# FF1 weight prefetch: a second buffer for the A22 weight block, earlier loads, and reordered Pool, ACT and store work around jobs 1 and REST + 1

A Trainium2 kernel in raw Bass, reviewed for correctness before it was run.

## The reference

~~~python
import jax, jax.numpy as jnp
from jax import lax
import numpy as np
D_MODEL = 1024
BATCH = 1
SEQ = 1024
DEPTH = 1
DEC_BATCH = 1
DEC_SEQ = 512
PAST_LEN = 128
MIX_WIDTH = D_MODEL
HEAD_DIM = 64
D_FOURIER = MIX_WIDTH // 2
D_LRU = MIX_WIDTH - D_FOURIER
N_FOURIER_HEADS = D_FOURIER // HEAD_DIM
N_LRU_HEADS = D_LRU // HEAD_DIM
D_IN = D_FOURIER + 2 * D_LRU
CONV_WIDTH = 4
CONV_PAD_LEFT = 2
CONV_PAD_RIGHT = CONV_WIDTH - 1 - CONV_PAD_LEFT
LRU_C = 8.0
D_FF = 4 * D_MODEL
N_MOD = 6
EPS = 1e-6
kernel_name = "hybrid_fnet_rglru_adaln_encoder"
def rms_norm(x, g):
    xf = x.astype(jnp.float32)
    y = xf * lax.rsqrt(jnp.mean(xf * xf, axis=-1, keepdims=True) + EPS)
    return (y * g.astype(jnp.float32)).astype(x.dtype)
def fourier_mixer(u, w_f):
    b, s, _ = u.shape
    uh = u.reshape(b, s, N_FOURIER_HEADS, HEAD_DIM).astype(jnp.float32)
    f = jnp.fft.fft2(uh, axes=(1, 3), norm="ortho").real.astype(u.dtype)
    y = jnp.einsum("bshd,hde->bshe", f, w_f)
    return y.reshape(b, s, D_FOURIER)
def centred_depthwise_conv(u, w, bias):
    s = u.shape[1]
    up = jnp.pad(u, ((0, 0), (CONV_PAD_LEFT, CONV_PAD_RIGHT), (0, 0)))
    out = bias
    for k in range(CONV_WIDTH):
        out = out + up[:, k:k + s, :] * w[k]
    return out
def _lru_combine(e1, e2):
    a1, b1 = e1
    a2, b2 = e2
    return a1 * a2, a2 * b1 + b2
def rglru_direction(x, w_r, b_r, w_i, b_i, lam, reverse):
    b, s, _ = x.shape
    xh = x.reshape(b, s, N_LRU_HEADS, HEAD_DIM)
    r = jax.nn.sigmoid(jnp.einsum("bshd,hde->bshe", xh, w_r) + b_r).reshape(b, s, D_LRU)
    i = jax.nn.sigmoid(jnp.einsum("bshd,hde->bshe", xh, w_i) + b_i).reshape(b, s, D_LRU)
    log_a = -LRU_C * r * jax.nn.softplus(-lam)
    a = jnp.exp(log_a)
    mult = jnp.sqrt(jnp.maximum(-jnp.expm1(2.0 * log_a), 0.0))
    bx = mult * (i * x)
    _, h = lax.associative_scan(_lru_combine, (a, bx), axis=1, reverse=reverse)
    return h
def bidirectional_rglru(u, w_rg, b_rg, w_ig, b_ig, lam):
    uf = u.astype(jnp.float32)
    w_rg = w_rg.astype(jnp.float32); b_rg = b_rg.astype(jnp.float32)
    w_ig = w_ig.astype(jnp.float32); b_ig = b_ig.astype(jnp.float32)
    lam = lam.astype(jnp.float32)
    h_fwd = rglru_direction(uf, w_rg[0], b_rg[0], w_ig[0], b_ig[0], lam[0], reverse=False)
    h_bwd = rglru_direction(uf, w_rg[1], b_rg[1], w_ig[1], b_ig[1], lam[1], reverse=True)
    return (h_fwd + h_bwd).astype(u.dtype)
def encoder_layer(x, c, g_mix, g_mlp, w_mod, b_mod, w_in, w_fourier, conv_w, conv_b,
                  w_rgate, b_rgate, w_igate, b_igate, lru_lambda, w_out, w_ff1, w_ff2):
    mod = jax.nn.silu(c.astype(jnp.float32)) @ w_mod.astype(jnp.float32) + b_mod.astype(jnp.float32)
    mod = mod.astype(x.dtype)[:, None, :]
    shift1, scale1, gate1, shift2, scale2, gate2 = jnp.split(mod, N_MOD, axis=-1)
    h = rms_norm(x, g_mix) * (1.0 + scale1) + shift1
    z = h @ w_in
    u_f = z[..., :D_FOURIER]
    u_r = z[..., D_FOURIER:D_FOURIER + D_LRU]
    u_g = z[..., D_FOURIER + D_LRU:]
    y_f = fourier_mixer(u_f, w_fourier)
    u_c = centred_depthwise_conv(u_r, conv_w, conv_b)
    y_r = bidirectional_rglru(u_c, w_rgate, b_rgate, w_igate, b_igate, lru_lambda) * jax.nn.gelu(u_g)
    mix = jnp.concatenate([y_f, y_r], axis=-1) @ w_out
    x = x + gate1 * mix
    h = rms_norm(x, g_mlp) * (1.0 + scale2) + shift2
    ff = jnp.square(jax.nn.relu(h @ w_ff1)) @ w_ff2
    return x + gate2 * ff
def trunk(x, c, g_mix, g_mlp, w_mod, b_mod, w_in, w_fourier, conv_w, conv_b,
          w_rgate, b_rgate, w_igate, b_igate, lru_lambda, w_out, w_ff1, w_ff2, g_final):
    for l in range(DEPTH):
        x = encoder_layer(x, c, g_mix[l], g_mlp[l], w_mod[l], b_mod[l], w_in[l], w_fourier[l],
                          conv_w[l], conv_b[l], w_rgate[l], b_rgate[l], w_igate[l], b_igate[l],
                          lru_lambda[l], w_out[l], w_ff1[l], w_ff2[l])
    return rms_norm(x, g_final)
def setup_inputs(seed: int = 0) -> dict:
    key = jax.random.key(seed)
    ks = jax.random.split(key, 24)
    f32 = jnp.float32
    nrm = lambda k, shape, scale: (jax.random.normal(k, shape, f32) * scale).astype(f32)
    a0 = jax.random.uniform(ks[18], (DEPTH, 2, D_LRU), f32, 0.9, 0.999)
    return {
        "x_prompt": nrm(ks[0], (BATCH, SEQ, D_MODEL), 1.0),
        "x_sample": nrm(ks[1], (DEC_BATCH, DEC_SEQ, D_MODEL), 1.0),
        "c_prompt": nrm(ks[2], (BATCH, D_MODEL), 1.0),
        "c_sample": nrm(ks[3], (DEC_BATCH, D_MODEL), 1.0),
        "g_mix": 1.0 + nrm(ks[4], (DEPTH, D_MODEL), 0.02),
        "g_mlp": 1.0 + nrm(ks[5], (DEPTH, D_MODEL), 0.02),
        "w_mod": nrm(ks[6], (DEPTH, D_MODEL, N_MOD * D_MODEL), 0.5 * D_MODEL ** -0.5),
        "b_mod": nrm(ks[7], (DEPTH, N_MOD * D_MODEL), 0.02),
        "w_in": nrm(ks[8], (DEPTH, D_MODEL, D_IN), D_MODEL ** -0.5),
        "w_fourier": nrm(ks[9], (DEPTH, N_FOURIER_HEADS, HEAD_DIM, HEAD_DIM), HEAD_DIM ** -0.5),
        "conv_w": nrm(ks[10], (DEPTH, CONV_WIDTH, D_LRU), 0.5),
        "conv_b": nrm(ks[11], (DEPTH, D_LRU), 0.02),
        "w_rgate": nrm(ks[12], (DEPTH, 2, N_LRU_HEADS, HEAD_DIM, HEAD_DIM), HEAD_DIM ** -0.5),
        "b_rgate": nrm(ks[13], (DEPTH, 2, N_LRU_HEADS, HEAD_DIM), 0.02),
        "w_igate": nrm(ks[14], (DEPTH, 2, N_LRU_HEADS, HEAD_DIM, HEAD_DIM), HEAD_DIM ** -0.5),
        "b_igate": nrm(ks[15], (DEPTH, 2, N_LRU_HEADS, HEAD_DIM), 0.02),
        "lru_lambda": jnp.log(a0) - jnp.log1p(-a0),
        "w_out": nrm(ks[16], (DEPTH, MIX_WIDTH, D_MODEL), MIX_WIDTH ** -0.5),
        "w_ff1": nrm(ks[17], (DEPTH, D_MODEL, D_FF), D_MODEL ** -0.5),
        "w_ff2": nrm(ks[19], (DEPTH, D_FF, D_MODEL), D_FF ** -0.5),
        "g_final": 1.0 + nrm(ks[20], (D_MODEL,), 0.02),
    }
def reference(x_prompt, x_sample, c_prompt, c_sample, g_mix, g_mlp, w_mod, b_mod, w_in,
              w_fourier, conv_w, conv_b, w_rgate, b_rgate, w_igate, b_igate, lru_lambda,
              w_out, w_ff1, w_ff2, g_final):
    y_prompt = trunk(x_prompt, c_prompt, g_mix, g_mlp, w_mod, b_mod, w_in, w_fourier, conv_w,
                     conv_b, w_rgate, b_rgate, w_igate, b_igate, lru_lambda, w_out, w_ff1,
                     w_ff2, g_final)
    y_sample = trunk(x_sample, c_sample, g_mix, g_mlp, w_mod, b_mod, w_in, w_fourier, conv_w,
                     conv_b, w_rgate, b_rgate, w_igate, b_igate, lru_lambda, w_out, w_ff1,
                     w_ff2, g_final)
    return (y_prompt, y_sample)
_drawn_inputs = setup_inputs
def setup_inputs(seed=0):
    import zlib
    import numpy as np
    out = dict(_drawn_inputs(seed))
    spreads = {}
    factors = {'g_mix': 8.0,
     'g_mlp': 18.057,
     'conv_b': 3.863,
     'b_rgate': 23.038,
     'b_igate': 8.0,
     'g_final': 8.049}
    for name, (base, spread) in spreads.items():
        noise = np.random.default_rng([zlib.crc32(name.encode()), seed]).standard_normal(out[name].shape)
        drawn = base * np.exp(spread * noise) if base else spread * noise
        out[name] = __import__('jax').numpy.asarray(drawn.astype(out[name].dtype))
    for name, factor in factors.items():
        out[name] = (out[name] * factor).astype(out[name].dtype)
    return out
~~~

## The kernel before

This version passed the check below.

Parts that the change does not touch are left out, as marked.

~~~python
from contextlib import ExitStack
import numpy as np
import concourse.bass as bass
from concourse import mybir
F32 = mybir.dt.float32
F32R = mybir.dt.float32r
ALU = mybir.AluOpType
ACT = mybir.ActivationFunctionType
AX = mybir.AxisListType
P = 128
CH = 512
SEQS = (1024, 512)
OFFS = (0, 1024)
T = sum(SEQS)
NCH = T // CH
SEQ_OF = (0, 0, 1)
D = 1024
KD = D // P
DF = 512
FT = DF // P
HEAD = 64
DFF = 4096
FB = 128
NB = DFF // FB
JB = FB // P
EPS = 1e-6
LRU_C = 8.0
NMOD = 6
NTILE = 3 * FT
ORDER = (0, 2, 1)
QC = CH // 2
HTOK = T // 2
NPAIR = NB // 2
GF = 4
REST = 4
JOBS = [(0, 0, CH)] + [(p, 0, HTOK) for p in range(1, NPAIR)]
JOBS.insert(REST + 1, (0, CH, HTOK))
NJ = len(JOBS)
A11, A12, A21, A22 = range(4)
P1, P5, P6, P2, P7, P3, P4 = range(7)
U2, C11, B11, C22, B22, C12, B12, T1, T3, T2, T4 = range(1, 12)
HI_ORDER = ((P1, P2, P3, P5, P6, P7, P4), (P1, P5, P6, P2, P3, P7, P4))
S_B11, S_T2, S_T3, S_T4, S_B21, S_T1, S_B22 = range(7)
NHID = 11
NSTEP = 7 * NPAIR // GF
SUM1, SUM2 = 4, 5
W2_PARTS = ((A11,), (A21, A22, A11), (A11, A21), (A22,), (A12,), (SUM1,), (A12, SUM2))
W2_ADDS = (0, 2, 1, 0, 0, 0, 1)
RAWS = 6
W2_OUT = ((0, 0), (0, 1), (1, 1), (1, 0), (0, 0), (1, 1), (0, 1))
DD = (2, 3, 0, 1)
LAST_ORDER = (3, 5, 0, 2, 4, 1)
NPOOL, NSMALL = 3, 2
SUM_AT = ({P5: 1, P6: 2, P7: 3, P4: 4}, {P5: 1, P6: 2, P4: 3, P7: 4})
BANKS = (((0, 0, CH),), ((0, CH, QC), (1, CH, QC)), ((1, 0, CH),), ((2, 0, CH),), ((2, CH, QC), (3, CH, QC)),
         ((3, 0, CH),))
BANK_ORDER = (3, 4, 5, 0, 1, 2)
NU = len(BANK_ORDER)
UNITS_OF = (2, 3, 5, 6)
TILES = [FT + j // 2 if j % 2 == 0 else 2 * FT + j // 2 for j in range(2 * FT)] + list(range(FT))
PADL, PADR = 2, 1
UPAD = (0, PADL + SEQS[0] + PADR)
UPADW = UPAD[1] + PADL + SEQS[1] + PADR
QS = CH // 2
NE, TC = QS + 1, QS + 2
TABW = 2 * (TC + 3 * QS)
EO_BANKS = ((3, 4), (6, 7))
PQ_BANKS = ((0, 1, 2), (6, 5, 0), (0, 1, 2), (0, 1, 2))
V_C = 0
V_BMOD = V_C + 2 * KD
V_GMIX = V_BMOD + NMOD * KD
V_GMLP = V_GMIX + KD
V_GFIN = V_GMLP + KD
V_CONVW = V_GFIN + KD
V_CONVB = V_CONVW + 4 * FT
V_BR = V_CONVB + FT
V_BI = V_BR + 2 * FT
V_LAM = V_BI + 2 * FT
NV = V_LAM + 2 * FT
SHIFT1, SCALE1, GATE1, SHIFT2, SCALE2, GATE2 = range(NMOD)
def build_encoder(nc, vec_d, xT_d, w_mod_d, w_mod1_d, w_in_d, w_gate_d, w_four_d, w_out_d, w_ff1_d, w_ff2_d,
                  dft_head_d, dft_seq_d, yT_d):
    ctx = ExitStack()
    def sem(name):
        return ctx.enter_context(nc.semaphore(name))
# ... lines 86 to 111 left out
    QT = 4 * T
    HALF = FT * QT
# ... lines 114 to 165 left out
    NQ = 4
    QF = D // NQ
# ... lines 168 to 172 left out
    HT = T // 2
    HOFF = (0, SEQS[0] // 2)
# ... lines 175 to 208 left out
    WO_ORDER = (0, 1, 2, 8, 9, 10, 3, 11, 6, 7, 12, 13, 4, 5, 14, 15)
# ... lines 210 to 225 left out
    t1_at, t2_at, t12_at, t4_at = X0, X0 + 32768, X0 + 16384, W0 + 24576
    t1_s, t1_lo, t1_hi = (place(n, [P, FT, CH], dt, t1_at + o) for n, dt, o in (
        ("t1_s", F32, 0), ("t1_lo", F32R, 0), ("t1_hi", F32R, 8192)))
    t2_s, t2_lo, t2_hi = (place(n, [P, FT, CH], dt, t2_at + o) for n, dt, o in (
        ("t2_s", F32, 0), ("t2_lo", F32R, 0), ("t2_hi", F32R, 8192)))
    t12_s, t12_lo, t12_hi = (place(n, [P, FT, CH], dt, t12_at + o) for n, dt, o in (
        ("t12_s", F32, 0), ("t12_lo", F32R, 0), ("t12_hi", F32R, 8192)))
    t4_s, t4_lo, t4_hi = (place(n, [P, FT, CH], dt, t4_at + o) for n, dt, o in (
        ("t4_s", F32, 0), ("t4_lo", F32R, 0), ("t4_hi", F32R, 8192)))
    t4b_s, t4b_lo, t4b_hi = (place(n, [P, FT, QC], dt, t4_at + 16384 + o) for n, dt, o in (
        ("t4b_s", F32, 0), ("t4b_lo", F32R, 0), ("t4b_hi", F32R, 4096)))
    def token_operand(i, part):
        if part == 0:
            return ((h2_f[:, 0], hi2_f[:, 0], lo2_f[:, 0]), (t1_s[:], t1_hi[:], t1_lo[:]),
                    (t2_s[:], t2_hi[:], t2_lo[:]), (h2_r[:, 0], hi2_r[:, 0], lo2_r[:, 0]),
                    (h2_f[:, 2], hi2_f[:, 2], lo2_f[:, 2]), (h2_r[:, 2], hi2_r[:, 2], lo2_r[:, 2]),
                    (t4_s[:], t4_hi[:], t4_lo[:]))[i]
        a, b = slice(0, QC), slice(QC, CH)
        return ((h2_f[:, 1, :, a], hi2_f[:, 1, :, a], lo2_f[:, 1, :, a]),
                (t12_s[:, :, a], t12_hi[:, :, a], t12_lo[:, :, a]),
                (t12_s[:, :, b], t12_hi[:, :, b], t12_lo[:, :, b]),
                (h2_r[:, 1, :, a], hi2_r[:, 1, :, a], lo2_r[:, 1, :, a]),
                (h2_f[:, 1, :, b], hi2_f[:, 1, :, b], lo2_f[:, 1, :, b]),
                (h2_r[:, 1, :, b], hi2_r[:, 1, :, b], lo2_r[:, 1, :, b]),
                (t4b_s[:], t4b_hi[:], t4b_lo[:]))[i]
    def hi_count(i, part):
        return 7 * part + HI_ORDER[part].index(i) + 1
    w1_raw = [place(f"w1_raw{b}", [P, FT * P], F32, W0 + 2048 * b) for b in range(4)]
    w1_hi = [place(f"w1_hi{i}", [P, FT * P], F32R, W0 + 8192 + 4096 * i) for i in range(4)]
    w1_lo = [place(f"w1_lo{i}", [P, FT * P], F32R, W0 + 10240 + 4096 * i) for i in range(4)]
    w1_s = [place(f"w1_s{i}", [P, FT * P], F32, W0 + 10240 + 4096 * i) for i in range(4)]
    w1_s2 = place("w1_s2", [P, FT * P], F32, W0 + 49152)
    hid_at = W0 + 51200
    def hid_tile(j, q):
        if j == S_T4:
            return hid[S_B11]
        return hid[S_T4] if j == S_B11 and q else hid[j]
    hid = [place(f"hid{j}", [P, HTOK], F32, hid_at + 3072 * o) for j, o in enumerate((0, 5, 1, 6, 3, 4, 2))]
    assert t4_at + 24576 <= W0 + 49152 and hid_at + 7 * 3072 <= nc.sbuf_usable_end
    w2_raw = [place(f"w2_raw{i}", [P, GF, CH], F32, A0 + o) for i, o in enumerate((
        0, 16384, 40960, 65536, 8192, 122880))]
    w2_hi = [place(f"w2_hi{i}", [P, GF, CH], F32R, A0 + o) for i, o in enumerate((24576, 32768))]
    w2_lo = [place(f"w2_lo{i}", [P, GF, CH], F32R, A0 + o) for i, o in enumerate((49152, 57344))]
    hin_at = (A0 + 98304, A0 + 73728, A0 + 110592)
    hin = [place(f"hin{i}", [P, GF, HTOK], F32, o) for i, o in enumerate(hin_at)]
    hin_lo = [place(f"hin_lo{i}", [P, GF, HTOK], F32R, o) for i, o in enumerate(hin_at)]
    hin_hi = [place(f"hin_hi{i}", [P, GF, HTOK], F32R, o) for i, o in enumerate((
        A0 + 131072, A0 + 86016, hid_at))]
    x2 = place("x2", [P, KD, T], F32, W0)
    fin_acc = place("fin_acc", [P, HTOK], F32, hid_at + 12288)
    fin_sq = [place(f"fin_sq{i}", [P, HTOK], F32, hid_at + 12288 + 3072 * (i + 1)) for i in range(2)]
    fin_b = place("fin_b", [P, 4, QC], F32, hin_at[1])
    fin_r = place("fin_r", [P, CH], F32, hin_at[1] + 4096)
    fin_s = place("fin_s", [P, QC], F32, hin_at[1] + 6144)
    fin_diag = place("fin_diag", [P, HTOK], F32, hid_at + 12288 + 9216)
    assert hid_at + 24576 <= nc.sbuf_usable_end
    x_mid = nc.dram_tensor("x_mid", (P, NCH, KD, CH), F32, kind="Internal").ap()
    hid_d = nc.dram_tensor("hid_all", (7, P, NPAIR, HTOK), F32, kind="Internal").ap()
    sum_d = nc.dram_tensor("w2_sums", (2, P, NPAIR, CH), F32, kind="Internal").ap()
    ps = ctx.enter_context(nc.psum_tensor("bank", [P, 8 * CH], F32))
    bank = [ps[:, i * CH:(i + 1) * CH] for i in range(8)]
    GB, MB, NBK = (4, 5, 7), 6, 7
    ld_vec, ld_dft, ld_win, ld_wg, ld_wf, ld_tab = map(
        sem, ("ld_vec", "ld_dft", "ld_win", "ld_wg", "ld_wf", "ld_tab"))
    ld_x = [sem(f"ld_x{c}") for c in range(NCH)]
    ld_first = [[sem(f"ld_first{q}_{h}") for h in range(1 if q else 2)] for q in range(NQ)]
    ld_x0 = sem("ld_x0_rest")
# ... lines 293 to 346 left out
    out_evac = sem("out_evac")
    op_sum = sem("op_sum")
    op_hi = sem("op_hi")
    op_lo = [sem(f"op_lo{i}") for i in range(7)]
    ld_w1 = [sem(f"ld_w1_{b}") for b in range(4)]
    st_x = [sem(f"st_x{c}") for c in range(NCH)]
    w1_sum, w1_hi_done, w1_lo_done = sem("w1_sum"), sem("w1_hi_done"), sem("w1_lo_done")
    ff1_mm = sem("ff1_mm")
    ff1_copy, ff1_sq = sem("ff1_copy"), sem("ff1_sq")
# ... lines 356 to 371 left out
    def after(eng, s, value):
        if not isinstance(value, int) or value > 0:
            eng.wait_ge(s, value)
    NLOAD = NCH * KD
    NN = NCH
    def shared(n):
        return n < NN
    ADDS = ((0, 1), (2, 3), (0, 2), (4, 5), (0, 4), (6, 7), (0, 6))
# ... lines 380 to 383 left out
    PARTS = ((0, 0), (1, 0), (0, 1), (1, 1), (0, 2), (1, 2), (0, 3), (1, 3), (2, 0), (2, 1), (2, 2), (2, 3))
# ... lines 385 to 416 left out
    LRU_ALL = 2 * FT
    def mod_count(s):
        return NQ + s - KD + 1
    MOD_AFTER = {(5, 2): 1, (10, 0): 2}
    AB_AFTER = 2 * FT + 1
    block = ctx.enter_context(nc.Block())
    @block.sync
    def _(sp):
# ... lines 425 to 468 left out
            if j == 2 * FT - 1:
                sp.wait_ge(wg_lo_done, FT)
                sp.dma_start(wf_raw[:], w_four_d).then_inc(ld_wf, 16)
        sp.wait_ge(lru_done, FT)
        sp.dma_start(raw_cos[:], dft_seq_d[:, 0:2]).then_inc(ld_tab, 16)
        sp.dma_start(raw_sin[0][:], dft_seq_d[:, 4]).then_inc(ld_sin, 16)
        sp.wait_ge(mod_cols, NQ + 2)
        sp.dma_start(raw_sin[1][:], dft_seq_d[:, 5]).then_inc(ld_tab, 16)
        sp.wait_ge(ld_sin, 16)
        sp.dma_start(raw_sin[0][0:1], dft_seq_d[0:1, 6]).then_inc(ld_sin, 16)
        def load_wo(i):
            if i < 3:
                sp.wait_ge(pq_mm, 3)
            else:
                sp.wait_ge(wo_lo_done, i - 2)
            half, d = divmod(WO_ORDER[i], KD)
            k0 = FT * (1 - half)
            sp.dma_start(wo_raw[i % 3][:], w_out_d[d, :, k0 * P:(k0 + FT) * P]).then_inc(ld_wo[i % 3], 16)
        for i in range(16):
            load_wo(i)
        sp.wait_ge(eo_mm, 2 * FT)
        for c in range(NCH):
            sp.dma_start(x[:, c, :, :], xT_d[:, c * CH:(c + 1) * CH].rearrange("(k p) n -> p k n", p=P)
                         ).then_inc(ld_x[c], 16)
        def spill(i):
            c = ORDER[i]
            sp.wait_ge(out_evac, (i + 1) * KD)
            sp.dma_start(x_mid[:, c], x[:, c]).then_inc(st_x[c], 16)
        def load_w1(q, blocks):
            pair = JOBS[q][0]
            for b in blocks:
                half = b % 2
                src = w_ff1_d[(b // 2) * NPAIR + pair, :, half * FT * P:(half + 1) * FT * P]
                sp.dma_start(w1_raw[b][:], src).then_inc(ld_w1[b], 16)
        def store_hid(q, j, step):
            pair, c0, c1 = JOBS[q]
            if step:
                sp.wait_ge(hid_step, NHID * q + step)
                if q == 0 and step in (B11, B22):
                    sp.wait_ge(first_relu, 2 if step == B11 else 6)
            else:
                sp.wait_ge(ff1_sq, q + 1)
            sp.dma_start(hid_d[j, :, pair, c0:c1], hid_tile(j, q)[:, c0:c1]).then_inc(st_hid[j], 16)
        def w2_freed(m):
            n = next(i for i in range(NSTEP) if first_load(i + 1) > m)
            j, g = divmod(n, GF)
            at = m - first_load(n)
            if j == 1 and at == 0:
                sp.wait_ge(w2_sum, sums_before(n) + 2)
                sp.wait_ge(st_sum[0][g], 16)
            elif at == 1:
                sp.wait_ge(w2_sum, sums_before(n) + 1)
            else:
                sp.wait_ge(w2_lo_done, n + 1)
                if j == 1:
                    sp.wait_ge(st_sum[1][g], 16)
        def load_w2(n):
            j, g = divmod(n, GF)
            for at, b in enumerate(W2_PARTS[j]):
                m = first_load(n) + at
                if m < RAWS:
                    sp.wait_ge(ff1_mm, 7 * (NJ - 1) + (P1, P7, P7, P3, P7, P6)[m] + 1)
                else:
                    w2_freed(m - RAWS)
                if b < SUM1:
                    tiles = slice((b % 2) * NPAIR + GF * g, (b % 2) * NPAIR + GF * (g + 1))
                    src = w_ff2_d[tiles, :, (b // 2) * CH:(b // 2 + 1) * CH].rearrange("t p n -> p t n")
                else:
                    sp.wait_ge(st_sum[b - SUM1][g], 16)
                    src = sum_d[b - SUM1, :, GF * g:GF * (g + 1)]
                sp.dma_start(w2_raw[m % RAWS][:], src).then_inc(ld_w2[m % RAWS], 16)
        def load_hin(n):
            j, g = divmod(n, GF)
            if n < 3:
                sp.wait_ge(ff1_mm, 7 * (NJ - 1) + (P5, P3, P6)[n] + 1)
            else:
                sp.wait_ge(ff2_mm, NU * (n - 2))
            sp.wait_ge(st_hid[j], 16 * (1 + max(q for q in range(NJ) if JOBS[q][0] // GF == g)))
            sp.dma_start(hin[n % 3][:], hid_d[j, :, GF * g:GF * (g + 1)]).then_inc(ld_hin[n % 3], 16)
        def load_step(n):
            load_w2(n)
            load_hin(n)
        def store_sums(n):
            g = n % GF
            for i in range(2):
                m = first_load(n) + 2 * i
                sp.wait_ge(w2_sum, sums_before(n) + i + 1)
                sp.dma_start(sum_d[i, :, GF * g:GF * (g + 1)], w2_raw[m % RAWS][:]).then_inc(st_sum[i][g], 16)
        spill(0)
        spill(1)
        sp.wait_ge(out_mm, 2 * KD + 2)
        load_w1(0, (A11, A21, A22, A12))
        spill(2)
        for q in range(NJ):
            if q > 0:
                store_hid(q - 1, S_B21, 0)
                if q > 1:
                    store_hid(q - 1, S_T4, T4)
            if q + 1 < NJ:
                sp.wait_ge(w1_sum, 4 * q + 3)
                sp.wait_ge(w1_lo_done, 7 * q + 1)
                load_w1(q + 1, (A11, A21))
                if q == 1:
                    store_hid(0, S_T4, T4)
                sp.wait_ge(w1_sum, 4 * q + 4)
                sp.wait_ge(w1_lo_done, 7 * q + 4)
                load_w1(q + 1, (A12,))
                sp.wait_ge(w1_lo_done, 7 * q + 7)
                load_w1(q + 1, (A22,))
            else:
                load_step(0)
            store_hid(q, S_B11, B11)
            if q + 1 == NJ:
                load_w2(1)
            store_hid(q, S_B22, B22)
            if q + 1 == NJ:
                load_hin(1)
            store_hid(q, S_T1, T1)
            store_hid(q, S_T3, T3)
            store_hid(q, S_T2, T2)
        store_hid(NJ - 1, S_B21, 0)
        store_hid(NJ - 1, S_T4, T4)
        load_step(2)
        sp.wait_ge(ff1_mm, 7 * NJ)
        for dst, src in ((x2[:, :, 0:CH], x_mid[:, 0]), (x2[:, :, CH:HTOK], x_mid[:, 1, :, 0:QC]),
                         (x2[:, :, HTOK:HTOK + CH], x_mid[:, 2]), (x2[:, :, HTOK + CH:T], x_mid[:, 1, :, QC:CH])):
            sp.dma_start(dst, src).then_inc(ld_xmid, 16)
        for n in range(3, NSTEP):
            load_step(n)
            if (n - 1) // GF == 1:
                store_sums(n - 1)
        def rows_of(q, a, b):
            return yT_d[2 * q * P:2 * (q + 1) * P, a:b].rearrange("(k p) n -> p k n", p=P)
        for q in range(4):
            sp.wait_ge(y_done, 2 * q + 2)
            sp.dma_start(rows_of(q, 0, HTOK), x2[:, 2 * q:2 * q + 2, 0:HTOK]).then_inc(st_y[q], 16)
        def store_big(d, e):
            rows = yT_d[d * P:e * P, 2 * CH:T].rearrange("(k p) n -> p k n", p=P)
            sp.dma_start(rows, x2[:, d:e, HTOK:HTOK + CH]).then_inc(st_big, 16)
        sp.wait_ge(y_done_p, 1)
        store_big(5, 6)
        sp.wait_ge(y_done, KD + 2)
# ... lines 611 to 627 left out
    def _(pe):
# ... lines 629 to 756 left out
        BT = 5
# ... lines 758 to 859 left out
        def ff1_product(q, i):
            o = 7 * q + i
            own = 2 * (q % 2)
            buf = {P1: own, P6: own, P7: own, P4: own, P5: 1, P2: 2 - own, P3: 3}[i] * 2 * CH
            pe.wait_ge(w1_lo_done, o + 1)
            if q == 0:
                pe.wait_ge(out_evac, 2 * KD + (5 if i == P1 else 7))
            elif q == 1:
                pe.wait_ge(out_evac, 3 * KD)
                pe.wait_ge(xn_done, xn_count(2 * NN))
            if i == P1:
                after(pe, hid_step, NHID * (q - 1) + C11)
            elif i == P5:
                after(pe, hid_step, NHID * (q - 1) + C22)
            elif i == P2:
                after(pe, ff1_copy, 4 * q)
            elif i == P3:
                after(pe, hid_step, NHID * (q - 1) + C12)
            else:
                pe.wait_ge(ff1_copy, 4 * q + {P6: 1, P7: 2, P4: 3}[i])
            _, c0, c1 = JOBS[q]
            parts = [part for part in range(2) if c0 <= CH * part < c1]
            for part in parts:
# ... lines 883 to 886 left out
                for kk in range(FT):
                    w = slice(kk * P, (kk + 1) * P)
                    m = three_more(out, w1_hi[o % 4][:, w], w1_lo[o % 4][:, w], v_hi[:, kk], v_lo[:, kk],
                                   i in (P1, P5, P2, P3) and kk == 0, kk == FT - 1)
            m.then_inc(ff1_mm, 1)
        for q in range(NJ):
            for i in range(7):
                ff1_product(q, i)
                if q == 0 and i == P5:
                    norm_sum(2 * NN - 1)
                elif q == 0 and i == P6:
                    norm_spread(2 * NN - 1)
        def fin_sum(h):
# ... lines 900 to 972 left out
    def _(act):
# ... lines 974 to 1238 left out
        for i in range(6, 12):
            split_wo_hi(i)
        act.wait_ge(eo_done, 2 * FT)
        act.wait_ge(e_done, 2 * FT)
        for c in range(NCH):
            for f in range(FT):
                act.activation(mix_hi_f[:, c, f, :], yf[:, c, f, :], ACT.Copy).then_inc(mixf_hi, 1)
            split_wo_hi(12 + c)
        split_wo_hi(15)
        def modulate(n, tiles=range(KD)):
            c = chunk_of(n)
            s = SEQ_OF[c]
            for k in tiles:
                m = n * KD + k
                act.wait_ge(xn_done, xn_count(n) + k + 1)
                act.activation((h2_f, h2_r)[k // FT][:, c, k % FT, :], n_t[k % 2][:], ACT.Identity,
                               bias=mod[:, SHIFT2, k, s:s + 1]).then_inc(hhi_done, 1)
        def token_hi(i, part):
            v, v_hi, _ = token_operand(i, part)
            if i in (P1, P2, P3):
                act.wait_ge(hhi_done, (2 * NN if part else NN + (2 if i == P3 else 1)) * KD)
            else:
                act.wait_ge(op_sum, 4 * part + SUM_AT[part][i])
            act.activation(v_hi, v, ACT.Copy).then_inc(op_hi, 1)
        def split_w1_hi(q, i):
            o = 7 * q + i
            if o < 4:
                act.wait_ge(out_mm, 2 * KD + 3)
            else:
                act.wait_ge(ff1_mm, o - 3)
            if i in (P1, P2, P4):
                b = {P1: A11, P2: A12, P4: A22}[i]
                act.wait_ge(ld_w1[b], 16 * (q + 1))
                src = w1_raw[b]
            else:
                act.wait_ge(w1_sum, 4 * q + {P5: 1, P6: 2, P7: 3, P3: 4}[i])
                src = w1_s2 if i == P6 else w1_s[o % 4]
            act.activation(w1_hi[o % 4][:], src[:], ACT.Copy).then_inc(w1_hi_done, 1)
        def ff1_out(q, i, j, step):
            _, c0, c1 = JOBS[q]
            buf = 2 * (q % 2) * 2 * CH
            act.wait_ge(ff1_mm, 7 * q + i + 1)
            if q > 1 or i != P1:
                after(act, hid_step, NHID * (q - 1) + step)
                after(act, st_hid[j], 16 * q)
            act.activation(hid_tile(j, q)[:, c0:c1], ps[:, buf + c0:buf + c1], ACT.Relu if i == P4 else ACT.Copy
                           ).then_inc(ff1_copy, 1)
            if i == P4:
                act.wait_ge(ff1_copy, 4 * q + 4)
                act.activation(hid[j][:, c0:c1], hid[j][:, c0:c1], ACT.Square).then_inc(ff1_sq, 1)
        def first_relu_square(j, step, n):
            t = hid[j][:, 0:CH]
            act.wait_ge(hid_step, step)
            act.activation(t, t, ACT.Relu).then_inc(first_relu, 1)
            act.wait_ge(first_relu, n)
            act.activation(t, t, ACT.Square).then_inc(first_relu, 1)
        for n in range(NN, 2 * NN):
            if n > NN:
                root(n - 1)
                diagonals(n - 1)
            square(n, 0)
            if n > NN:
                modulate(n - 1)
            for k in range(1, KD):
                if n == NN + 1 and k == 3:
                    token_hi(P1, 0)
                    token_hi(P2, 0)
                elif n == NN + 2 and k == 2:
                    token_hi(P3, 0)
                    split_w1_hi(0, P1)
                    token_hi(P5, 0)
                elif n == NN + 2 and k == 3:
                    token_hi(P6, 0)
                elif n == NN + 2 and k == 4:
                    token_hi(P7, 0)
                    split_w1_hi(0, P5)
                elif n == NN + 2 and k == 5:
                    split_w1_hi(0, P6)
                    split_w1_hi(0, P2)
                elif n == NN + 2 and k == 6:
                    token_hi(P4, 0)
                square(n, k)
        def split_w2_hi(n):
            m = first_load(n)
            if n < 2:
                act.wait_ge(ff1_mm, 7 * (NJ - 1) + (P1, P7)[n] + 1)
            else:
                act.wait_ge(ff2_mm, NU * (n - 1))
# ... lines 1327 to 1332 left out
        def split_hin_hi(n):
            act.wait_ge(ld_hin[n % 3], 16 * (n // 3 + 1))
            if n < 2:
                act.wait_ge(ff1_mm, 7 * (NJ - 1) + (P6, P3)[n] + 1)
            elif n == 2:
                for j in range(7):
# ... lines 1339 to 1360 left out
                act.wait_ge(ff2_evac, NU * 6 + 5 + u)
            act.activation(fin_b[:, 2 * u + i], x2[:, d, HTOK + CH:T], ACT.Square).then_inc(small_sqd, 1)
        def fin_root(h):
            act.wait_ge(norm_mm, 2 * NN + h + 1)
            after(act, rstd_done, (2 * NN + h) * h)
            act.activation(sd_half[:], bank[6][:, 0:6], ACT.Sqrt, bias=eps[:], scale=1.0 / D).then_inc(sd_done, 1)
        ff1_out(0, P1, S_B11, T1)
        split_w1_hi(0, P7)
        root(2 * NN - 1)
        diagonals(2 * NN - 1)
        split_w1_hi(0, P3)
        ff1_out(0, P6, S_T3, T2)
        split_w1_hi(0, P4)
        modulate(2 * NN - 1, range(4))
        split_w1_hi(1, P1)
        ff1_out(0, P7, S_B22, T2)
        modulate(2 * NN - 1, range(4, KD))
        token_hi(P1, 1)
        split_w1_hi(1, P5)
        token_hi(P5, 1)
        split_w1_hi(1, P6)
        first_relu_square(S_B11, B11, 1)
        first_relu_square(S_T3, B12, 3)
        ff1_out(0, P4, S_B21, T4)
        for q in range(1, NJ):
            ff1_out(q, P1, S_B11, T1)
            if q == 1:
                token_hi(P6, 1)
                split_w1_hi(1, P2)
                first_relu_square(S_B22, B22, 5)
                token_hi(P2, 1)
                token_hi(P3, 1)
                split_w1_hi(1, P7)
                split_w1_hi(1, P3)
                ff1_out(1, P6, S_T3, T2)
                token_hi(P7, 1)
                token_hi(P4, 1)
            else:
                split_w1_hi(q, P7)
                split_w1_hi(q, P3)
                ff1_out(q, P6, S_T3, T2)
            split_w1_hi(q, P4)
            if q in (1, REST + 1):
                ff1_out(q, P7, S_B22, T2)
            if q + 1 < NJ:
                split_w1_hi(q + 1, P1)
            else:
                split_w2_hi(0)
                split_hin_hi(0)
            if q not in (1, REST + 1):
                ff1_out(q, P7, S_B22, T2)
            if q + 1 < NJ:
                split_w1_hi(q + 1, P5)
                split_w1_hi(q + 1, P6)
            if q == REST:
                split_w1_hi(q + 1, P2)
            ff1_out(q, P4, S_B21, T4)
            if q + 1 < NJ and q != REST:
                split_w1_hi(q + 1, P2)
        for n in range(NSTEP):
            if n + 1 < NSTEP - 1:
                split_w2_hi(n + 1)
                split_hin_hi(n + 1)
            if n in (17, 21):
                for e in range(4):
                    fin_square((n - 17) // 4 // 2, 4 * ((n - 17) // 4) + e)
            elif n == 22:
                fin_root(0)
            elif n == 25:
                split_hin_hi(n + 2)
# ... lines 1431 to 1455 left out
    def _(dve):
# ... lines 1457 to 1640 left out
        for g in range(LRU_ALL):
# ... lines 1642 to 1653 left out
            if g % 2 == 1:
                lru_root(g)
            if following and not last:
                conv_split(g // 2 + 1)
            if g == 3:
# ... lines 1659 to 1776 left out
        def token_sum(step, part):
            v = {i: token_operand(i, part)[0] for i in range(7)}
            dve.wait_ge(hhi_done, (2 * NN - 1 + part) * KD)
            after(dve, op_sum, 4 * part + SUM_AT[part][(P5, P6, P7, P4)[step - 1]] - 1)
            if step == 1:
                dve.wait_ge(st_x[1 if part else 0], 16)
                m = dve.tensor_tensor(v[P5], v[P7], v[P1], ALU.subtract)
            elif step == 2:
                if part == 0:
                    dve.wait_ge(st_x[2], 16)
                m = dve.tensor_tensor(v[P6], v[P3], v[P5], ALU.subtract)
            elif step == 3:
                m = dve.tensor_tensor(v[P7], v[P3], v[P7], ALU.subtract)
            else:
                dve.wait_ge(out_mm, 3 * KD if part else 2 * KD + 6)
                m = dve.tensor_tensor(v[P4], v[P2], v[P6], ALU.subtract)
            m.then_inc(op_sum, 1)
        def token_lo(i, part):
            v, v_hi, v_lo = token_operand(i, part)
            dve.wait_ge(op_hi, hi_count(i, part))
            at = SUM_AT[part]
            dve.wait_ge(op_sum, 4 * part + {P1: 1, P5: 2, P6: at[P4], P2: at[P4], P7: at[P7], P3: at[P7], P4: at[P4]}[i])
            dve.tensor_tensor(v_lo, v, v_hi, ALU.subtract).then_inc(op_lo[i], 1)
        for i in range(NCH):
# ... lines 1801 to 1803 left out
            for d in range(KD):
# ... lines 1805 to 1820 left out
                elif i == 2 and d == 2:
                    token_lo(P1, 0)
                elif i == 2 and d == 3:
                    token_sum(3, 0)
# ... lines 1825 to 1828 left out
                elif i == 2 and d == 6:
                    token_lo(P6, 0)
            add_square(NN + i, KD - 1)
        def hid_out(q, step):
# ... lines 1833 to 1842 left out
            elif step == C11:
                dve.wait_ge(ff1_copy, 4 * q + 1)
                dve.wait_ge(ff1_mm, 7 * q + P2 + 1)
                m = dve.tensor_tensor(slot[S_B11][:, cols], out_of(2 - own), slot[S_B11][:, cols], ALU.add)
            elif step == C22:
                dve.wait_ge(ff1_copy, 4 * q + 3)
                m = dve.tensor_tensor(slot[S_B22][:, cols], out_of(1), slot[S_B22][:, cols], ALU.add)
            elif step == C12:
                dve.wait_ge(ff1_mm, 7 * q + P3 + 1)
                dve.wait_ge(hid_step, at + U2)
                m = dve.tensor_tensor(slot[S_T3][:, cols], out_of(3), slot[S_T3][:, cols], ALU.add)
# ... lines 1854 to 1871 left out
            else:
                dve.wait_ge(hid_step, at + T2)
                dve.wait_ge(ff1_sq, q + 1)
                if q:
                    dve.wait_ge(st_hid[S_T4], 16 * q)
                else:
                    dve.wait_ge(st_hid[S_B11], 16)
                m = dve.tensor_tensor(slot[S_T4][:, cols], slot[S_B21][:, cols], slot[S_T2][:, cols], ALU.subtract)
            m.then_inc(hid_step, 2 if q == 0 and step in (C11, C22, C12) else 1)
        def w1_add(q, i):
            o = 7 * q + i
            dve.wait_ge(ff1_mm, o - 3)
            dve.wait_ge(w1_sum, 4 * q + (2 if i == P7 else 3))
            if i == P7:
                m = dve.tensor_tensor(w1_s[o % 4][:], w1_raw[A11][:], w1_raw[A21][:], ALU.subtract)
            else:
                dve.wait_ge(ld_w1[A12], 16 * (q + 1))
                m = dve.tensor_tensor(w1_s[o % 4][:], w1_raw[A12][:], w1_s2[:], ALU.subtract)
            m.then_inc(w1_sum, 1)
        def w2_add(n):
# ... lines 1892 to 1949 left out
        def final_small(tiles):
            dve.wait_ge(norm_bc, 2 * NN + 2)
            final(tiles, HTOK + CH, T, bank[7][:, 0:QC])
        token_lo(P2, 0)
        token_lo(P7, 0)
        rstd(2 * NN - 1)
        token_lo(P3, 0)
        norm_apply(2 * NN - 1, range(4))
        token_lo(P4, 0)
        norm_apply(2 * NN - 1, range(4, KD))
        hid_out(0, U2)
        hid_out(0, C11)
        token_sum(1, 1)
        token_lo(P1, 1)
        hid_out(0, C22)
        hid_out(0, C12)
        token_sum(2, 1)
        token_lo(P5, 1)
        token_sum(4, 1)
        token_lo(P6, 1)
        hid_out(0, T1)
        hid_out(0, T3)
        token_lo(P2, 1)
        hid_out(0, T2)
        token_sum(3, 1)
        token_lo(P7, 1)
        token_lo(P3, 1)
        token_lo(P4, 1)
        hid_out(0, T4)
        for q in range(1, NJ):
            for step in (U2, C11, B11):
# ... lines 1981 to 1983 left out
            for step in (C22, B22, C12, B12, T1, T3, T2):
                hid_out(q, step)
            if q == REST:
                w1_add(q + 1, P7)
                w1_add(q + 1, P3)
            hid_out(q, T4)
        for n in range(NSTEP):
            j, g = divmod(n, GF)
# ... lines 1992 to 2039 left out
    def _(pool):
# ... lines 2041 to 2058 left out
            pool.wait_ge(wg_hi_done, f + 1)
            pool.tensor_tensor(wg_lo[:].rearrange("p g m -> p (g m)"), wg_raw[:],
                               wg_hi[:].rearrange("p g m -> p (g m)"), ALU.subtract).then_inc(wg_lo_done, 1)
        pool.wait_ge(win_lo_done, 2)
        split_win_lo(2)
        split_wg_lo(0)
        for j in range(2, NTILE):
            if j + 1 < NTILE:
                split_win_lo(j + 1)
            if j % 2 == 1 and j < 2 * FT:
                split_wg_lo(j // 2)
        for c in range(2):
            for f in range(FT):
                pool.wait_ge(mixr_hi, FT * c + f + 1)
                pool.tensor_tensor(lo_r[:, c, f, :], yr[:, f, c * CH:(c + 1) * CH], hi_r[:, c, f, :],
                                   ALU.subtract).then_inc(mixr_lo, 1)
        for i in range(16):
            pool.wait_ge(wo_hi_done, i + 1)
            pool.tensor_tensor(wo_lo[WO_ORDER[i]][:].rearrange("p k m -> p (k m)"), wo_raw[i % 3][:],
                               wo_hi[WO_ORDER[i]][:].rearrange("p k m -> p (k m)"), ALU.subtract
                               ).then_inc(wo_lo_done, 1)
        def w1_add(q, i):
            o = 7 * q + i
            if i != P6:
                if o < 4:
                    pool.wait_ge(out_mm, 2 * KD + 3)
                else:
                    pool.wait_ge(ff1_mm, o - 3)
            if i == P5:
                if q == REST + 2:
                    pool.wait_ge(w1_sum, 4 * q)
                pool.wait_ge(ld_w1[A21], 16 * (q + 1))
                pool.wait_ge(ld_w1[A22], 16 * (q + 1))
                m = pool.tensor_tensor(w1_s[o % 4][:], w1_raw[A21][:], w1_raw[A22][:], ALU.add)
            elif i == P6:
                pool.wait_ge(ld_w1[A11], 16 * (q + 1))
                pool.wait_ge(w1_sum, 4 * q + 1)
                if q == 0:
                    pool.wait_ge(out_mm, 2 * KD + 5)
                else:
                    pool.wait_ge(w1_lo_done, 7 * q - 4)
                m = pool.tensor_tensor(w1_s2[:], w1_s[(o - 1) % 4][:], w1_raw[A11][:], ALU.subtract)
            elif i == P7:
                m = pool.tensor_tensor(w1_s[o % 4][:], w1_raw[A11][:], w1_raw[A21][:], ALU.subtract)
            else:
                pool.wait_ge(ld_w1[A12], 16 * (q + 1))
                pool.wait_ge(w1_sum, 4 * q + 2)
                m = pool.tensor_tensor(w1_s[o % 4][:], w1_raw[A12][:], w1_s2[:], ALU.subtract)
            m.then_inc(w1_sum, 1)
        def w1_split_lo(q, i):
            o = 7 * q + i
            pool.wait_ge(w1_hi_done, o + 1)
            if i == P5:
                pool.wait_ge(w1_sum, 4 * q + 2)
            src = {P1: w1_raw[A11], P2: w1_raw[A12], P4: w1_raw[A22], P6: w1_s2}.get(i, w1_s[o % 4])
            pool.tensor_tensor(w1_lo[o % 4][:], src[:], w1_hi[o % 4][:], ALU.subtract).then_inc(w1_lo_done, 1)
        def w2_split_lo(n):
            m = first_load(n) + (2 if n // GF == 1 else 0)
            if n < 2:
                pool.wait_ge(ff1_mm, 7 * (NJ - 1) + (P2, P3)[n] + 1)
            pool.wait_ge(w2_hi_done, n + 1)
            pool.tensor_tensor(w2_lo[n % 2][:].rearrange("p t n -> p (t n)"),
                               w2_raw[m % RAWS][:].rearrange("p t n -> p (t n)"),
                               w2_hi[n % 2][:].rearrange("p t n -> p (t n)"), ALU.subtract).then_inc(w2_lo_done, 1)
        for q in range(NJ):
            w1_split_lo(q, P1)
            w1_add(q, P5)
            w1_add(q, P6)
            w1_split_lo(q, P5)
            w1_split_lo(q, P6)
            w1_split_lo(q, P2)
            if q != REST + 1:
                w1_add(q, P7)
                w1_add(q, P3)
            w1_split_lo(q, P7)
            w1_split_lo(q, P3)
            w1_split_lo(q, P4)
        for n in range(NSTEP):
            w2_split_lo(n)
        pool.wait_ge(big_r, 1)
        for i in range(NPOOL):
            d = KD - NPOOL + i
            pool.wait_ge(scaled, i + 1)
            pool.tensor_tensor(x2[:, d, HTOK:HTOK + CH], x2[:, d, HTOK:HTOK + CH], fin_r[:], ALU.mult
                               ).then_inc(y_done_p, 1)
        pool.wait_ge(small_r, 1)
        for i in range(NSMALL):
            d = KD - NSMALL + i
            pool.wait_ge(scaled, NPOOL + i + 1)
            pool.tensor_tensor(x2[:, d, HTOK + CH:T], x2[:, d, HTOK + CH:T], fin_s[:], ALU.mult).then_inc(y_done_p, 1)
    ctx.close()
def kernel(**inputs):
    import concourse.bacc as bacc
    from concourse.bass_utils import run_bass_kernel_spmd as run
    a = {k: np.asarray(v) for k, v in inputs.items()}
    def columns(v):
        return np.ascontiguousarray(np.asarray(v).reshape(-1, P).T)
    vec = np.concatenate([columns(v) for v in (
        a["c_prompt"], a["c_sample"], a["b_mod"], a["g_mix"], a["g_mlp"], a["g_final"], a["conv_w"],
        a["conv_b"], a["b_rgate"], a["b_igate"], a["lru_lambda"])], axis=1)
    def block_diagonal(w):
        lead = w.shape[:-3]
        out = np.zeros(lead + (w.shape[-3] // 2, P, P), w.dtype)
        out[..., :HEAD, :HEAD] = w[..., 0::2, :, :]
        out[..., HEAD:, HEAD:] = w[..., 1::2, :, :]
        return out
    xT = np.concatenate([a["x_prompt"][0].T, a["x_sample"][0].T], axis=1)
    w_in = a["w_in"][0].reshape(KD, P, NTILE, P).transpose(2, 1, 0, 3).reshape(NTILE, P, KD * P)
# ... lines 2167 to 2182 left out
    for name, v in (("vec", vec), ("xT", xT), ("w_mod", a["w_mod"][0][:, 2 * D:]), ("w_mod1", w_mod1),
# ... lines 2184 to 2188 left out
        args[f"{name}_d"] = nc.dram_tensor(f"in_{name}", v.shape, mybir.dt.from_np(v.dtype),
                                           kind="ExternalInput").ap()
    args["yT_d"] = nc.dram_tensor("out_yT", (D, T), F32, kind="ExternalOutput").ap()
# ... lines 2192 to 2196 left out
~~~

## The change

The change lets the `A22` block of the next FF1 job load together with `A11` and `A21`, instead of waiting for the last weight split of the current job. For that, `A22` gets a second SBUF home, `w1_raw_even`, in the free space after the seven `hid` tiles, and `w1_block(b, q)` picks the buffer for each job. In job 1 the Pool and ACT order is also changed so that the `P3` weight sum and split come after the last token sum. The `S_T4` store of the job before `REST + 1` moves behind the weight loads, as was already done for job 1.

~~~diff
--- before.py
+++ after.py
@@ -255,8 +255,11 @@
     w1_lo = [place(f"w1_lo{i}", [P, FT * P], F32R, W0 + 10240 + 4096 * i) for i in range(4)]
     w1_s = [place(f"w1_s{i}", [P, FT * P], F32, W0 + 10240 + 4096 * i) for i in range(4)]
     w1_s2 = place("w1_s2", [P, FT * P], F32, W0 + 49152)
     hid_at = W0 + 51200
+    w1_raw_even = place("w1_raw_even", [P, FT * P], F32, hid_at + 21504)
+    def w1_block(b, q):
+        return w1_raw_even if b == A22 and q in (2, 4, 6) else w1_raw[b]
     def hid_tile(j, q):
         if j == S_T4:
             return hid[S_B11]
         return hid[S_T4] if j == S_B11 and q else hid[j]
@@ -498,9 +501,9 @@
             pair = JOBS[q][0]
             for b in blocks:
                 half = b % 2
                 src = w_ff1_d[(b // 2) * NPAIR + pair, :, half * FT * P:(half + 1) * FT * P]
-                sp.dma_start(w1_raw[b][:], src).then_inc(ld_w1[b], 16)
+                sp.dma_start(w1_block(b, q)[:], src).then_inc(ld_w1[b], 16)
         def store_hid(q, j, step):
             pair, c0, c1 = JOBS[q]
             if step:
                 sp.wait_ge(hid_step, NHID * q + step)
@@ -561,21 +564,22 @@
         spill(2)
         for q in range(NJ):
             if q > 0:
                 store_hid(q - 1, S_B21, 0)
-                if q > 1:
+                if q not in (1, REST + 1):
                     store_hid(q - 1, S_T4, T4)
             if q + 1 < NJ:
                 sp.wait_ge(w1_sum, 4 * q + 3)
                 sp.wait_ge(w1_lo_done, 7 * q + 1)
-                load_w1(q + 1, (A11, A21))
-                if q == 1:
-                    store_hid(0, S_T4, T4)
+                load_w1(q + 1, (A11, A21, A22) if q else (A11, A21))
+                if q in (1, REST + 1):
+                    store_hid(q - 1, S_T4, T4)
                 sp.wait_ge(w1_sum, 4 * q + 4)
                 sp.wait_ge(w1_lo_done, 7 * q + 4)
                 load_w1(q + 1, (A12,))
-                sp.wait_ge(w1_lo_done, 7 * q + 7)
-                load_w1(q + 1, (A22,))
+                if q == 0:
+                    sp.wait_ge(w1_lo_done, 7)
+                    load_w1(1, (A22,))
             else:
                 load_step(0)
             store_hid(q, S_B11, B11)
             if q + 1 == NJ:
@@ -1268,9 +1272,9 @@
                 act.wait_ge(ff1_mm, o - 3)
             if i in (P1, P2, P4):
                 b = {P1: A11, P2: A12, P4: A22}[i]
                 act.wait_ge(ld_w1[b], 16 * (q + 1))
-                src = w1_raw[b]
+                src = w1_block(b, q)
             else:
                 act.wait_ge(w1_sum, 4 * q + {P5: 1, P6: 2, P7: 3, P3: 4}[i])
                 src = w1_s2 if i == P6 else w1_s[o % 4]
             act.activation(w1_hi[o % 4][:], src[:], ACT.Copy).then_inc(w1_hi_done, 1)
@@ -1390,11 +1394,11 @@
                 first_relu_square(S_B22, B22, 5)
                 token_hi(P2, 1)
                 token_hi(P3, 1)
                 split_w1_hi(1, P7)
-                split_w1_hi(1, P3)
                 ff1_out(1, P6, S_T3, T2)
                 token_hi(P7, 1)
+                split_w1_hi(1, P3)
                 token_hi(P4, 1)
             else:
                 split_w1_hi(q, P7)
                 split_w1_hi(q, P3)
@@ -2088,9 +2092,9 @@
                 if q == REST + 2:
                     pool.wait_ge(w1_sum, 4 * q)
                 pool.wait_ge(ld_w1[A21], 16 * (q + 1))
                 pool.wait_ge(ld_w1[A22], 16 * (q + 1))
-                m = pool.tensor_tensor(w1_s[o % 4][:], w1_raw[A21][:], w1_raw[A22][:], ALU.add)
+                m = pool.tensor_tensor(w1_s[o % 4][:], w1_raw[A21][:], w1_block(A22, q)[:], ALU.add)
             elif i == P6:
                 pool.wait_ge(ld_w1[A11], 16 * (q + 1))
                 pool.wait_ge(w1_sum, 4 * q + 1)
                 if q == 0:
@@ -2109,9 +2113,9 @@
             o = 7 * q + i
             pool.wait_ge(w1_hi_done, o + 1)
             if i == P5:
                 pool.wait_ge(w1_sum, 4 * q + 2)
-            src = {P1: w1_raw[A11], P2: w1_raw[A12], P4: w1_raw[A22], P6: w1_s2}.get(i, w1_s[o % 4])
+            src = {P1: w1_raw[A11], P2: w1_raw[A12], P4: w1_block(A22, q), P6: w1_s2}.get(i, w1_s[o % 4])
             pool.tensor_tensor(w1_lo[o % 4][:], src[:], w1_hi[o % 4][:], ALU.subtract).then_inc(w1_lo_done, 1)
         def w2_split_lo(n):
             m = first_load(n) + (2 if n // GF == 1 else 0)
             if n < 2:
@@ -2126,12 +2130,19 @@
             w1_add(q, P6)
             w1_split_lo(q, P5)
             w1_split_lo(q, P6)
             w1_split_lo(q, P2)
-            if q != REST + 1:
+            if q == 1:
+                w1_add(q, P7)
+                w1_split_lo(q, P7)
+                pool.wait_ge(op_sum, 8)
+                w1_add(q, P3)
+            elif q != REST + 1:
                 w1_add(q, P7)
                 w1_add(q, P3)
-            w1_split_lo(q, P7)
+                w1_split_lo(q, P7)
+            else:
+                w1_split_lo(q, P7)
             w1_split_lo(q, P3)
             w1_split_lo(q, P4)
         for n in range(NSTEP):
             w2_split_lo(n)
~~~

## The check

The check is the build for the chip, then a run in the instruction-level simulator with its race detector on. The run must end, and the outputs must be finite and agree with the reference within bounds. The ways it can end:

A. it passes
B. a data race: two accesses to the same memory (SBUF, PSUM or DRAM) that nothing orders, a PSUM bank conflict among them
C. a semaphore race: a wait that different increments can meet, or an increment or clear that is not ordered with a wait and can change what the wait sees
D. deadlock or hang: instructions wait on each other for ever, whether the build finds the cycle, the simulator stops, or the run times out
E. NaN or inf turns up in an output or on the way
F. wrong values: finite, but they differ from the reference by more than the check allows
G. a read of memory that was never written or still holds another tile's data, or an access out of bounds
H. the build refuses the kernel: no space, an operand or instruction that the hardware rules do not allow, or a check of the builder such as low-precision accumulation
I. the chip stops the program with an error

## The review, before the run

**Sizes.** `NB` = 4096/128 = 32 and `NPAIR` = 16, so `JOBS` has 1 + 15 + 1 entries and `NJ` = 17. The weight loads serve jobs 0 to 16.

**Least trusted: `w1_block` against the early load.** `return w1_raw_even if b == A22 and q in (2, 4, 6) else w1_raw[b]` alternates buffers only up to job 7. The A22 homes for jobs 1 to 8 are raw, even, raw, even, raw, even, raw, raw. From job 7 on, every job uses `w1_raw[A22]`.

The load is early for every `q >= 1`: `load_w1(q + 1, (A11, A21, A22) if q else (A11, A21))`. It comes after only `w1_sum >= 4*q + 3` and `w1_lo_done >= 7*q + 1`. The old wait for `7 * q + 7` survives only under `if q == 0`.

Trip 7 in numbers:
- SP waits for `w1_sum >= 31` (the P7 sum of job 7) and `w1_lo_done >= 50` (the P1 split of job 7).
- It then starts the DMA of job 8's A22 into `w1_raw[A22]`.
- Job 7 still has two reads of those bytes to make: ACT's `split_w1_hi(7, P4)` and Pool's `w1_split_lo(7, P4)`, which brings `w1_lo_done` to 56.
- ACT's wait `ld_w1[A22] >= 128` is already met by job 7's own load, so it does not order the read against the new DMA. Pool's `w1_hi_done` wait does not either.

The DMA write and both reads are unordered. The same holds in trips 7 to 15. If the DMA lands first, P4 multiplies by the next pair's block, so values would be wrong as well.

**Trips 1 to 6 are safe.** Load q+1 goes to the buffer last used by job q-1 (or is the first use of `w1_raw_even`). `w1_lo_done >= 7*q + 1` implies that job q-1's P4 split, count 7q, is done. ACT's read precedes that through `w1_hi_done`.

**A11, A21, A12.** Their last reads are P7's sum, P1's split, P3's sum and P2's split. All are covered by the unchanged thresholds.

**Load semaphores.** Two A22 loads are never in flight together. Pool's `w1_add(q, P5)` waits for `ld_w1[A22] >= 16*(q+1)` before the `w1_sum` value that releases SP. At q = 5 the DVE P7 add waits for `w1_sum >= 22`, which keeps that chain. The hazard of two DMAs sharing one count, from the Trainium skill's "DMA: Bandwidth & Descriptors", is therefore avoided.

**Placement.** The hid tiles end at `hid_at + 21504`. `w1_raw_even` occupies 21504 to 23552, inside the asserted 24576. It aliases `fin_diag`, which by its name belongs to the final norm. The first load into it follows `w1_sum >= 7`, behind `ff1_mm >= 8`. That needs job 1's first product, whose waits cover `out_evac`, `xn_done` and the part-1 operands.

**Deadlock, job 1.**
- Pool's `op_sum >= 8` needs `token_sum(3, 1)`, after DVE's `hid_out(0, T2)` and `token_lo(P2, 1)`.
- That needs ACT's `token_hi(P2, 1)`, which comes before the moved `split_w1_hi(1, P3)`.
- `ff1_out(1, P6)` needs T2 and the S_T3 store, neither of which needs job 1's P3 sum.
- `w1_split_lo(1, P7)` needs only ACT's earlier P7 split.

No cycle. The `w1_hi_done` and `op_hi` orders are kept.

**Deadlock, job 5.** The deferred S_T4 store waits behind `w1_sum >= 23`. DVE makes that sum before `hid_out(4, T4)`, whose only wait for a store is for four earlier S_T4 stores. No cycle.

**Counts and types.** Each job still makes four `w1_sum`, seven hi and seven lo increments. The new tile has the shape and dtype of the old one, and numerics are otherwise unchanged.

Chances: A 3%, B 90%, C 2%, D 1%, E 0.5%, F 2.5%, G 0.5%, H 0.5%, I 0%.

Forecast: B.

## The result

The version failed with a data race.

~~~text
RaceCondition: Single-core race (core 0)
READ(w1_raw3_209) without proper synchronization with prior op WRITE(w1_raw3_209) that updates ld_w1_3 to 144, but this READ only waited on ld_w1_3 >= 128. The prior op is SDMA packets on HWDGE queue of SP (qSPDynamicHW) engines 0,1,2,3,4,5,6,7,8,9,10,11,12,13,14,15 (#158 on engine 0).
Prior Instruction I-556 :  SP DMACopy out=[dt.float32@w1_raw3_209_set:[[512, 128], [1, 512]]] in=[dt.float32@in_w_ff1_set+3015168:[[1024, 128], [1, 512]]] queue=qSPDynamicHW mode=Copy oob_is_err=True cce_op=AluOpType.bypass single_packet=False ant_dge_precooked=True  update:S[ld_w1_3]+=16
Current Instruction I-10740 : ACT Activation wait:S[ld_w1_3]>=128 out=[dt.float32r@w1_hi3_213_set:[[512, 128], [1, 512]]] in=[dt.float32@w1_raw3_209_set:[[512, 128], [1, 512]], 0, 1, 0] func=ActivationFunctionType.Copy  update:S[w1_hi_done]++1
~~~

## The repair

A later version passed the same check. Against the failing version:

~~~diff
--- before.py
+++ after.py
@@ -252,19 +252,19 @@
         return 7 * part + HI_ORDER[part].index(i) + 1
     w1_raw = [place(f"w1_raw{b}", [P, FT * P], F32, W0 + 2048 * b) for b in range(4)]
     w1_hi = [place(f"w1_hi{i}", [P, FT * P], F32R, W0 + 8192 + 4096 * i) for i in range(4)]
     w1_lo = [place(f"w1_lo{i}", [P, FT * P], F32R, W0 + 10240 + 4096 * i) for i in range(4)]
     w1_s = [place(f"w1_s{i}", [P, FT * P], F32, W0 + 10240 + 4096 * i) for i in range(4)]
     w1_s2 = place("w1_s2", [P, FT * P], F32, W0 + 49152)
     hid_at = W0 + 51200
     w1_raw_even = place("w1_raw_even", [P, FT * P], F32, hid_at + 21504)
     def w1_block(b, q):
-        return w1_raw_even if b == A22 and q in (2, 4, 6) else w1_raw[b]
+        return w1_raw_even if b == A22 and q and q % 2 == 0 else w1_raw[b]
     def hid_tile(j, q):
         if j == S_T4:
             return hid[S_B11]
         return hid[S_T4] if j == S_B11 and q else hid[j]
     hid = [place(f"hid{j}", [P, HTOK], F32, hid_at + 3072 * o) for j, o in enumerate((0, 5, 1, 6, 3, 4, 2))]
     assert t4_at + 24576 <= W0 + 49152 and hid_at + 7 * 3072 <= nc.sbuf_usable_end
     w2_raw = [place(f"w2_raw{i}", [P, GF, CH], F32, A0 + o) for i, o in enumerate((
         0, 16384, 40960, 65536, 8192, 122880))]
     w2_hi = [place(f"w2_hi{i}", [P, GF, CH], F32R, A0 + o) for i, o in enumerate((24576, 32768))]
~~~

## Why

**The fault.** `w1_block` picks the second A22 buffer only `if b == A22 and q in (2, 4, 6)`. Every other job uses `w1_raw[b]`, so jobs 7 and 8, and every pair of neighbours after them, share one buffer. The early load nevertheless runs in every trip from 1 onwards: `load_w1(q + 1, (A11, A21, A22) if q else (A11, A21))`. The old guard on A22, `w1_lo_done` at `7 * q + 7`, remains only for trip 0.

**Placing the message.** The read waits for `ld_w1_3 >= 128`. In `act.wait_ge(ld_w1[b], 16 * (q + 1))` that gives q = 7. The write that brings the semaphore to 144 is the ninth load, that of job 8.

The source offset agrees. `JOBS` has (0, CH, HTOK) at index 5, so `JOBS[8]` is pair 7. A22 is b = 3, hence tile 16 + 7 = 23, and 23 × 131072 + 512 = 3015168, the printed offset.

The destination `w1_hi3` agrees too. P4 is product 6, so o = 7·7 + 6 = 55, and 55 % 4 = 3. The instruction is `split_w1_hi(7, P4)`.

**Order of events.** In trip 7 SP waits for `w1_sum >= 31` and `w1_lo_done >= 50`. The 50th low split is P1 of job 7. SP then starts job 8's A22 load into `w1_raw[A22]`. Job 7's P4 split on ACT has yet to read that buffer, and Pool's `w1_split_lo(7, P4)` follows it.

ACT's wait for 128 was met by job 7's own load. It therefore neither holds back the new write nor waits for it. The old wait, `w1_lo_done >= 56` in trip 7, covered both reads.

**The repair.** One line changes, in `w1_block`: `if b == A22 and q and q % 2 == 0`. Even jobs from 2 to 16 now use `w1_raw_even`, while job 0 and all odd jobs use `w1_raw[A22]`. From trip 1 on, the load for job q+1 goes to the buffer that job q−1 last used, or in trip 1 to a buffer no job has used.

Job q−1's last reader is Pool's P4 split, which brings `w1_lo_done` to 7q. SP's wait for `7 * q + 1` covers it. ACT's read is covered as well, because Pool first waits for `w1_hi_done`. In trip 7 the buffer's last reader gives 49, below 50. Jobs 0 and 1 still share a buffer, but trip 0 keeps its wait for 7.

This is a cure: each A22 load is now ordered after the last read of the block it overwrites. All other lines of the change, such as the moved P3 work on Pool and ACT and the deferred `S_T4` store, stay as they were in the version that passed, so they did not cause the failure.

**Not settled.** The output shows a single report. By the code, trips 8 to 15 have the same gap, but no report shows them. The message does not say which bytes ACT would have read.

## On a chip

Yes, it could do harm: no wait stops job 8's block from landing before ACT and Pool have split job 7's A22, so P4 could silently use weights of the next pair, or a high part of job 7's block with a low part computed as job 8's block minus that high part. This rests on the code and on the Trainium skill's "Trainium Architecture — The Big Picture", which calls unsynchronised concurrent access to the same memory a real hazard; how often it would strike is not shown.

## The review in hindsight

The review named the fault and chose the right letter. The deciding step was to list the buffer of each job in turn ("raw, even, raw, even, raw, even, raw, raw") and set it against the load's condition, which holds for every `q >= 1`.

It then worked trip 7 with numbers: SP's thresholds of 31 and 50, the P4 reads still to come, and ACT's wait of 128 already met. The tool reported exactly that wait and that job's load. Noting that an already met `ld_w1` wait orders nothing against the next load kept it from passing the read as guarded.

It also put wrong values behind the race, which fits a check that runs the race detector along with the simulator. Its account of trips 1 to 6 as safe is the very argument by which the repaired line holds for all later trips.

## What to carry to other kernels

When a wait is dropped because a buffer has become two, list the buffer of each trip up to the last one and check that no two neighbouring trips share it wherever the early load runs. A selector written as a list of trip numbers needs checking over every trip in which the wait is relaxed. A reader's wait on its own load count can show that its data arrived, but does not hold back the next load into the same bytes; where the readers run on other engines than the loader, as here, that needs a wait by the loader that covers every reader of the old data.
